# A change to a kernel

A Trainium2 kernel in raw Bass. Each change is traced through the code before it is run; then its result is given, and at the end why.

## The inputs

From the reference program:

~~~python
D_MODEL = 1024
BATCH = 1
SEQ = 256
DEPTH = 2
GRID_W = 64
CTX_LEN = 256
HEAD_DIM = 64
ROPE_THETA = 10000.0
Q_BLOCK = 128
MLA_HEADS = 8
MLA_Q_RANK = 256
MLA_KV_RANK = 128
MLA_NOPE = 64
MLA_ROPE = 32
MLA_V = 64
SWA_HEADS = 8
SWA_KV_HEADS = 2
SWA_GROUP = SWA_HEADS // SWA_KV_HEADS
WINDOW = 128
DIFF_HEADS = D_MODEL // (2 * HEAD_DIM)
D_FF = 2816
ALPHA = (2 * DEPTH) ** 0.25
BETA = (8 * DEPTH) ** -0.25
LN_EPS = 1e-5
RMS_EPS = 1e-6
NEG_INF = -1e30
N_EVEN = (DEPTH + 1) // 2
N_ODD = DEPTH // 2
EVEN_Q_SIZES = (MLA_Q_RANK, SWA_HEADS * HEAD_DIM)
EVEN_KV_SIZES = (MLA_KV_RANK, MLA_ROPE, SWA_KV_HEADS * HEAD_DIM, SWA_KV_HEADS * HEAD_DIM)
EVEN_Q_COLS = sum(EVEN_Q_SIZES)
EVEN_IN = EVEN_Q_COLS + sum(EVEN_KV_SIZES)
EVEN_OUT = MLA_HEADS * MLA_V + SWA_HEADS * HEAD_DIM
DIFF_QK_COLS = DIFF_HEADS * 2 * HEAD_DIM
ODD_IN = 3 * DIFF_QK_COLS
ODD_OUT = DIFF_HEADS * 2 * HEAD_DIM
DEPTH_2 = 1
D_MIX = 2 * D_MODEL
D_SSD = D_MIX // 2
D_SC = D_MIX - D_SSD
CHUNK = 128
def setup_inputs(seed=0):
    out = dict(first_inputs(seed))
    for name, value in second_inputs(seed + 1).items():
        if name != "x":
            out[name + "_2"] = value
    return out
def setup_inputs(seed=0):
    import zlib
    import numpy as np
    out = dict(_drawn_inputs(seed))
    spreads = {}
    factors = {'b_mod': 4.126,
     'ffn_conv_b': 6.977,
     'mla_q_norm': 8.0,
     'mla_w_qb': 3.184,
     'mla_kv_norm': 8.0,
     'swa_sink': 8.0,
     'diff_lam_q1': 3.116,
     'diff_lam_k2': 5.614,
     'diff_subln_g': 35.689,
     'sc_norm_2': 3.288,
     'norm_ffn_2': 2.896,
     'router_group_b_2': 33.216,
     'router_expert_b_2': 3.875,
     'norm_final_2': 22.785}
    for name, (base, spread) in spreads.items():
        noise = np.random.default_rng([zlib.crc32(name.encode()), seed]).standard_normal(out[name].shape)
        drawn = base * np.exp(spread * noise) if base else spread * noise
        out[name] = __import__('jax').numpy.asarray(drawn.astype(out[name].dtype))
    for name, factor in factors.items():
        out[name] = (out[name] * factor).astype(out[name].dtype)
    return out
~~~

## The kernel

This version passes the check below. Parts that the changes do not touch are left out, as marked.

~~~python
import math
from contextlib import ExitStack, nullcontext
import numpy as np
import concourse.bass as bass
from concourse import mybir
F32 = mybir.dt.float32
F32R = mybir.dt.float32r
ALU = mybir.AluOpType
ACT = mybir.ActivationFunctionType
AX = mybir.AxisListType
D = 1024
F = 2816
NF = F // 128
S = 256
# ... lines 15 to 38 left out
    at, n = {}, 0
# ... lines 40 to 48 left out
        at[name] = (n, cols)
# ... lines 50 to 52 left out
    at, n = {}, 0
# ... lines 54 to 59 left out
        at[name] = (n, cols)
# ... lines 61 to 82 left out
    at, n = const_layout()
# ... lines 84 to 123 left out
RAW = ("qb", "kvb", "mod", "modc", "eg", "eu", "ed")
FIRST_TILES = ((0, 128, "kept.qa", 0), (128, 128, "kept.qa", 1), (256, 128, "kept.kv"), (320, 96, "kept.kr"),
               (416, 128, "kept.ks"), (544, 128, "kept.vs"))
FIRST = 672
def chunk_plan():
# ... lines 129 to 137 left out
    p += [(("kvb", 0), 768)]
    for half in range(2):
        p += [(("qb", half), 768)] + [(("kvb", 1), 256)] * half
# ... lines 141 to 154 left out
        up = [(("eu", x, i), 2048) for i in range(2) for x in (e, partner(e))] if e < NP else []
# ... lines 156 to 159 left out
def ffn_plan(l):
    p = []
    for half in range(2):
        for i in range(HALF):
            f = HALF * half + i
            p.append((("gu", l, f), 2048))
# ... lines 166 to 183 left out
def host_chunk(x, key):
# ... lines 185 to 203 left out
    if kind == "kvb":
# ... lines 205 to 211 left out
    if kind == "gu":
# ... lines 213 to 251 left out
    at, n = vec_layout()
# ... lines 253 to 289 left out
    def up(self, name, *key):
        signal = name.split(".")[0]
        assert self.home.setdefault(signal, self.engine) == self.engine, name
        n = self.count[signal] = self.count.get(signal, 0) + 1
        assert self.value.setdefault((name,) + key, n) == n, (name, key)
        return (self.final[signal] if self.final else None), 1
    def at(self, name, *key):
        if not self.final:
            return None, 1
        return self.final[name.split(".")[0]], self.value[(name,) + key]
# ... lines 300 to 321 left out
def build(nc, wts, xin, meta, vecs, conds, csts, gains, out):
# ... lines 323 to 325 left out
    index = {key: n for n, (key, _) in enumerate(plan)}
    with ExitStack() as ctx:
        sb = lambda name, shape: ctx.enter_context(nc.sbuf_tensor(name, shape, F32))
        sem = lambda name: ctx.enter_context(nc.semaphore(name))
        X = sb("X", [128, 8, 512])
# ... lines 331 to 346 left out
        arena = sb("arena", [128, ARENA])
# ... lines 348 to 373 left out
        up, at = marks.up, marks.at
# ... lines 375 to 378 left out
        def B(*key):
            return ps[:, banks.of[key], :]
# ... lines 381 to 434 left out
        def act_high(e, n, ahead=3):
            for i in range(high_at[0], min(n + ahead, len(plan))):
                high_at[0] = i + 1
                if whole[i]:
                    continue
                e.wait_ge(*landed(i))
                if turn[i] >= SPLITS:
                    e.wait_ge(*at("used", chunk_of_turn[turn[i] - SPLITS]))
                e.activation(split_parts(i)[0], raw(i), ACT.Copy).then_inc(*up("high", i))
        def dve_low(e, n, ahead=2):
            short = plan[n][0][:2] == ("gu", 0) and plan[n][0][2] and n + 1 < len(plan) and plan[n + 1][0][0] == "mod"
# ... lines 446 to 452 left out
        def weights(e, n):
            if whole[n]:
                e.wait_ge(*landed(n))
                return raw(n)
            e.wait_ge(*at("low", n))
            return split_parts(n)
# ... lines 459 to 473 left out
        def four_tiles(e, cs, o, x, names, arrive, high=None):
            w = weights(e, cs[0])
# ... lines 476 to 500 left out
        def pe_mod(e, l, c):
            g, k, steps = mod_step(l, c)
            n = index["mod", l, c]
            w = weights(e, n)
# ... lines 505 to 523 left out
        def act_mod(e, l, c, ahead=3):
            g, k, steps = mod_step(l, c)
            n = index["mod", l, c]
            act_high(e, n, ahead)
            if k == steps - 1:
# ... lines 529 to 531 left out
                e.activation(mrow[:, :], B("mod", l, g), ACT.Copy).then_inc(*up("mrow", l, g))
# ... lines 533 to 568 left out
        def pe_block_mod(e, f):
            n = index["modc", f]
            w = weights(e, n)
# ... lines 572 to 578 left out
        def act_block_mod(e, f):
# ... lines 580 to 582 left out
            e.activation(mrow[:, 256 * (f % 2):256 * (f % 2) + 256], B("modc", f)[:, 0:256],
                         ACT.Copy).then_inc(*up("mrow", "block", f))
# ... lines 585 to 651 left out
        def pe_norm(e, N, between=(), warm=None):
# ... lines 653 to 659 left out
            if warm is not None:
                weights(e, warm)
# ... lines 662 to 667 left out
        def act_shift(e, N):
            e.wait_ge(*at("moments.shift_sums", N.tag))
            e.activation(N.SH, B("shift_sums", N.tag)[:, 0:N.q], ACT.Copy).then_inc(*up("shift_row", N.tag))
# ... lines 671 to 755 left out
        def act_norm(e, N, y, full=True):
# ... lines 757 to 759 left out
            if tag in ROOT_FIRST:
                c = index["dout", 3]
                act_high(e, c, next_pair(c))
# ... lines 763 to 766 left out
            for j in range(8):
# ... lines 768 to 776 left out
                e.activation(H[0][:, j, :], hb, ACT.Copy).then_inc(*up("norm_high", tag, j))
# ... lines 778 to 819 left out
        def pe_out_pair(e, key, src, arrive, n, tag):
            c = index[key + (0,)]
            bs = [bank(e, "out", key, m) for m in range(2)]
            two_tiles(e, c, weights(e, c), [ps[:, b, 0:n] for b in bs], src, key + (0,), True, (arrive,))
# ... lines 824 to 826 left out
        def pe_out(e, key, nk, src, arrive, n, mt_per, l, tag, mean=True, pair=False, between=()):
# ... lines 828 to 830 left out
            for i in range(1 if pair else 0, 8 // mt_per):
                c = index[key + (i,)]
                w = weights(e, c)
# ... lines 834 to 866 left out
        def act_out(e, key, mt_per, tag=None):
            for i in range(8 // mt_per):
                c = index[key + (i,)]
                if tag == "n11" and i == 6:
                    act_high(e, c, index["win", 1] + 1 - c)
                elif i < 8 // mt_per - 1 or tag not in ROOT_FIRST:
                    act_high(e, c, next_pair(c) if tag and i == 8 // mt_per - 1 or (tag, i) == ("n10", 1) else 3)
                if tag:
                    for j in range(i * mt_per, i * mt_per + mt_per):
                        act_out_sums(e, NORMS[tag], j)
                        if tag == "n10" and j == 2:
                            act_high(e, c, index["gu", 1, 0] + 1 - c)
# ... lines 879 to 916 left out
                    if j == 2 and tag in NORMS:
                        dve_shift(e, NORMS[tag], nxt)
        def ffn_parts(n):
            h2 = lambda a: PARTS[:, a * HALF * 512:a * HALF * 512 + HALF * n].rearrange("p (a b) -> p a b", a=HALF)
            return h2(0), h2(1)
        class Ffn:
            def __init__(self, l, n, arrive, tag):
                area(2 * HALF * 512)
                self.l, self.n, self.arrive, self.tag = l, n, arrive, tag
                self.T, self.SG = area(3, n), area(3, n)
        def pe_ffn(e, F_):
            l, n = F_.l, F_.n
            H = parts(8, n)
            for half in range(2):
                if half == 0:
                    bs = [(bank(e, "gate", l, f), bank(e, "up", l, f)) for f in range(2)]
                    if l:
                        pe_warm(e, bs[0][0], 2, split_parts(index["gu", l, 0])[0])
                    four_tiles(e, [index["gu", l, f] for f in range(2)], [[ps[:, b, 0:n] for b in bf] for bf in bs], H,
                               [("gu", l, f) for f in range(2)], ("norm_low", F_.arrive), ("norm_high", F_.arrive))
                for i in range(HALF):
                    f = HALF * half + i
                    if f < 2:
                        bg, bu = bs[f]
                    else:
                        c = index["gu", l, f]
                        w = weights(e, c)
                        bg, bu = bank(e, "gate", l, f), bank(e, "up", l, f)
                        two_tiles(e, c, w, (ps[:, bg, 0:n], ps[:, bu, 0:n]), H, ("gu", l, f), False)
                    banks.give(bg, "conv", l, f, 1)
                    banks.give(bu, "gated", l, f)
                    for m in MODS_OF.get(f, ()) if l == 0 else ():
                        pe_mod(e, 1, m)
                    if l and f == HALF + 4:
                        pe_joint_sums(e)
                pe_mod_end(e)
                pe_out(e, ("down", l, half), HALF, ffn_parts(n), lambda k: ("part_low", l, HALF * half + k), n, 1, l, F_.tag,
                       half == 1)
        def through(l, f):
            return index["gu", l, f + 2] + 1 - index["gu", l, f]
        def act_ffn(e, F_, put_off):
            l, n = F_.l, F_.n
            H2 = ffn_parts(n)
            for half in range(2):
                for i in range(HALF):
                    f = HALF * half + i
                    z = f % 3
                    c = index["gu", l, f]
                    if l == 0 or i == 0:
                        act_high(e, c, through(l, f) if f < 2 else 4 if f in MODS_OF else 3)
                    e.wait_ge(*at("tile", "gu", l, f))
                    if f >= 3:
# ... lines 969 to 980 stand in the diff
                    e.activation(H2[0][:, i, :], F_.SG[:, z, :], ACT.Copy).then_inc(*up("part_high", l, f))
                    if put_off:
                        put_off.pop(0)()
                    for m in MODS_OF.get(f, ()) if l == 0 else ():
                        act_mod(e, 1, m)
                act_out(e, ("down", l, half), 1, F_.tag if half else None)
        def dve_ffn(e, F_, gt_from, fold_next=None):
            l, n = F_.l, F_.n
            H2 = ffn_parts(n)
            nh = n // 256
            for half in range(2):
                for i in range(HALF):
                    f = HALF * half + i
                    z = f % 3
                    c = index["gu", l, f]
                    g3 = B("gate", l, f)[:, 0:n].rearrange("p (s t) -> p s t", s=nh)
                    t3 = F_.T[:, z, :].rearrange("p (s t) -> p s t", s=nh)
                    if l == 0 or i == 0:
                        dve_low(e, c, through(l, f) if f < 2 else 2)
                    e.wait_ge(*at("middle", l, f))
                    e.scalar_tensor_tensor(out=t3[:, :, 1:256], in0=g3[:, :, 0:255], scalar=V(f"cw{l}", f),
                                           in1=t3[:, :, 1:256], op0=ALU.mult, op1=ALU.add).then_inc(*up("conv", l, f, 0))
                    e.wait_ge(*at("conv", l, f, 0))
                    e.scalar_tensor_tensor(out=t3[:, :, 0:255], in0=g3[:, :, 1:256], scalar=V(f"cw{l}", 44 + f),
                                           in1=t3[:, :, 0:255], op0=ALU.mult, op1=ALU.add).then_inc(*up("conv", l, f, 1))
                    if l and i < HALF - 1:
                        dve_low(e, c, 3)
                    e.wait_ge(*at("silu", l, f))
                    e.wait_ge(*at("used", c))
                    e.tensor_tensor(F_.SG[:, z, :], F_.SG[:, z, :], B("up", l, f)[:, 0:n],
                                    ALU.mult).then_inc(*up("gated", l, f))
                    if l and f == 0:
                        dve_low(e, c, index["gu", 1, 3] + 1 - c)
                    e.wait_ge(*at("part_high", l, f))
                    e.tensor_tensor(H2[1][:, i, :], F_.SG[:, z, :], H2[0][:, i, :].bitcast(F32),
                                    ALU.subtract).then_inc(*up("part_low", l, f))
                    if l and i == HALF - 1:
                        dve_low(e, c, 3)
                    for m in MODS_OF.get(f, ()) if l == 0 else ():
                        dve_mod(e, 1, m)
                    if l and f == HALF + 2:
                        dve_joint_sums(e)
                    if l and f == HALF + 6:
                        dve_joint_copy(e)
                dve_mod_end(e)
                if half and fold_next:
                    dve_fold(e, *fold_next)
                key = ("down", l, half)
                dve_out(e, key, n, 1, l, 40, F_.tag if half else key,
                        ("y", ("down", l, 0)) if half else ("residual", gt_from))
        TMP0 = [None]
        turned_keys = []
# ... lines 1033 to 1050 left out
        QN, QM, KM, VM = area(2, 512), area(4, 512), area(4, 512), area(4, 512)
# ... lines 1052 to 1070 left out
        Qd = X[:, :, 256:512]
# ... lines 1072 to 1093 left out
        def pe_inputs(e):
            e.wait_ge(*at("cond"))
            pe_block_mod(e, 0)
            w = weights(e, index["abk", 0])
# ... lines 1098 to 1101 left out
            for k in range(8):
                c = index["abk", k // 2]
                w = weights(e, c)
# ... lines 1105 to 1141 left out
        def pe_tiles(e, c, tiles, ends=True, n=512, halfway=None):
            w = weights(e, c)
# ... lines 1144 to 1152 left out
        def act_keep(e, dst, m, name, done, n=512):
            e.wait_ge(*done)
            e.activation(dst, B(*name)[0:m, 0:n], ACT.Copy).then_inc(*up(*name))
# ... lines 1156 to 1175 left out
        def act_first_block(e, j):
# ... lines 1177 to 1184 left out
            e.activation(HP[0][:, j, :], HT[:, j % 3, :], ACT.Copy).then_inc(*up("h_high", j))
        def act_inputs(e):
            e.wait_ge(*COND)
            e.activation(scond[:, :], cond[:, 0:46], ACT.Silu).then_inc(*up("cond"))
            act_high(e, index["abk", 0], 1)
            act_block_mod(e, 0)
            for j in range(8):
# ... lines 1192 to 1194 left out
                if j % 2 == 0 and j < 6:
                    act_high(e, index["abk", j // 2 + 1], 1)
                if j == 6:
                    act_high(e, index["abq", 0], 1)
# ... lines 1199 to 1205 left out
            act_keep(e, KS[:, :], 128, ("kept.ks",), done[4])
# ... lines 1207 to 1209 left out
            act_high(e, c[1], 1)
# ... lines 1211 to 1215 left out
            for j in range(8):
                e.activation(X[:, j, :], X[:, j, :], ACT.Copy, scale=ALPHA).then_inc(*up("residual", "x", j))
            act_keep(e, QS[:, 1, :], 128, ("kept.qs", 1), at("used", c[0]))
            e.wait_ge(*at("turned.vs"))
            e.activation(VS, B("turned.vs").rearrange("p (c m) -> p c m", c=4), ACT.Copy).then_inc(*up("vs_tokens"))
# ... lines 1221 to 1237 left out
        def dve_inputs(e):
            dve_low(e, index["abk", 0], 1)
            for j in range(8):
                dve_first_block(e, j)
                if j % 2 and j < 7:
                    dve_low(e, index["abk", j // 2 + 1], 1)
            c = [index["abq", i] for i in range(2)]
            dve_low(e, c[0], 1)
            dve_low(e, c[1], 1)
            e.wait_ge(*VEC)
            e.wait_ge(*CST)
            dve_rms(e, "kept.qa", 2, RS[:, :], lambda m: QA[:, m, :], "qnorm", lambda m: QN[:, m, :])
            dve_rms(e, "kept.kv", 1, HT[:, 2, :], lambda m: KV[:, :], "kvnorm", lambda m: KV[:, :])
            dve_rope(e, ("kept.ks",), KS, 128, "cos128", "sin128", TMPA)
            dve_rope(e, ("kept.kr",), KR, 96, "cos96", "sin96", TMPA)
            e.wait_ge(*at("rope", "kept.kr"))
            for h in range(4):
                e.tensor_copy(KM[64:96, h, :], KR[64:96, :]).then_inc(*up("rope.key", h))
            for i in range(8, 12):
                dve_mod(e, 0, i)
            dve_mod_end(e)
        def pe_keys(e, w, i, h):
            b = bank(e, "keys", h)
            e.matmul(ps[:, b, :], w[:, 64 * i:64 * i + 128], KV[:, :], start=True, stop=True).then_inc(*up("key_tile", h))
            banks.give(b, "keys", h + 1)
        def act_keys(e, h):
            e.wait_ge(*at("key_tile", h))
            for s in range(2):
                e.activation(KM[0:64, (h + s) % 4, :], B("keys", h)[64 * s:64 * s + 64, :],
                             ACT.Copy).then_inc(*up("keys", h + s))
        def pe_queries(e, w, i, h):
            b = bank(e, "queries", h)
            for k in range(2):
                t = e.matmul(ps[0:96, b, :], w[:, 384 * k + 96 * i:384 * k + 96 * i + 96], QN[:, k, :], start=k == 0,
                             stop=k == 1)
            t.then_inc(*up("query_tile", h))
            banks.give(b, "queries", h)
        def act_queries(e, h):
            e.wait_ge(*at("query_tile", h))
            e.activation(QM[0:96, h % 4, :], B("queries", h)[0:96, :], ACT.Copy).then_inc(*up("queries", h))
        def dve_queries(e, h):
            dve_rope(e, ("qm", h), QM[:, h % 4, :], 96, "cos96", "sin96", TMPA, ("queries", h))
        PREPARED_AT = {0: 2, 1: 3, 3: 4, 4: 5, 6: 6, 7: 7}
        ROPED_AT = {step + 1: h for step, h in PREPARED_AT.items()}
        def turned_at(i):
            return (21, 22) if i == 23 else (23,) if i == 24 else (i - 2,) if 2 <= i < 23 else ()
        WINDOW_ROPED_AT = {6: 0, 9: 1, 10: 2, 11: 3}
        MODS_AT = {(9 if i < 9 else 13) + i: 12 + i for i in range(12)}
        def pe_prepare(e, h):
            pe_queries(e, weights(e, index["qb", h // 4]), h % 4, h)
            if h % 2 == 0:
                pe_keys(e, weights(e, index["kvb", h // 4]), h % 4, h)
        def act_prepare(e, h):
# ... lines 1291 to 1304 stand in the diff
                    pe_scores(e, i)
                if i in PREPARED_AT:
                    pe_prepare(e, PREPARED_AT[i])
                if i in MODS_AT and i > 20:
                    pe_mod(e, 0, MODS_AT[i])
                if 0 <= i - 3:
                    pe_values(e, i - 3)
                if i in MODS_AT and i <= 20:
                    pe_mod(e, 0, MODS_AT[i])
                for j in turned_at(i):
# ... lines 1315 to 1327 stand in the diff
                    act_scores(e, i)
                if i in PREPARED_AT:
                    act_prepare(e, PREPARED_AT[i])
                if 0 <= i - 4:
                    act_values_high(e, i - 4)
                for j in turned_at(i)[:1]:
                    act_turn(e, j)
                if 0 <= i - 3 < len(UNITS):
                    act_values(e, i - 3)
                for j in turned_at(i)[1:]:
                    act_turn(e, j)
                if i in MODS_AT:
                    act_mod(e, 0, MODS_AT[i])
        def dve_heads(e):
            for h in range(2):
                dve_queries(e, h)
            dve_low(e, index["qb", 1])
            for i in range(len(UNITS) + 4):
                if 0 <= i - 2 < len(UNITS):
                    dve_share(e, i - 2)
                if i in ROPED_AT and ROPED_AT[i] % 2:
                    dve_queries(e, ROPED_AT[i])
                if i < len(UNITS):
                    dve_scores(e, i)
                if 0 <= i - 4:
                    dve_values(e, i - 4)
                if i in ROPED_AT and ROPED_AT[i] % 2 == 0:
                    dve_queries(e, ROPED_AT[i])
                if i in WINDOW_ROPED_AT:
                    m = WINDOW_ROPED_AT[i]
                    dve_rope(e, ("kept.qs", m), QS[:, m, :], 128, "cos128", "sin128", TMPA)
                if i in MODS_AT and i <= 20:
                    dve_mod(e, 0, MODS_AT[i])
                for j in turned_at(i):
                    dve_turn(e, j)
                if i in MODS_AT and i > 20:
                    dve_mod(e, 0, MODS_AT[i])
                if 0 <= i - 4:
                    dve_values_low(e, i - 4)
            dve_low(e, index["kvb", 1])
            dve_mod_end(e)
        UNITS = [(kind, p, lat, qt) for kind, pairs in (("mla", range(0, 8, 2)), ("swa", range(4))) for p in pairs
                 for lat, qt in ((1, 0), (1, 1), (0, 0))]
        def heads(unit):
            kind, p = unit[:2]
            return (p, p + 1) if kind == "mla" else (p, p + 4)
        def out_tile(unit):
            return unit[1] // 2 if unit[0] == "mla" else 4 + unit[1]
        def columns(rows, j):
            n = 2 if UNITS[j][2] else 4
            return rows[:, 4 * (j % 4):4 * (j % 4) + n]
        def column(rows, j, s, q):
# ... lines 1380 to 1446 left out
            e.wait_ge(*at("max.shift", j))
            for s in range(2):
                if j >= 3:
                    e.wait_ge(*at("turned_p", j - 3, s))
                elif z == 2 and s == 0:
                    e.wait_ge(*at("rope.key", 3))
                for q in range(query_tiles(j)):
                    t = e.activation(PA3[z][s][:, n * q:n * q + n], B("scores", j, s)[:, n * q:n * q + n], ACT.Exp,
                                     bias=column(nm, j, s, q), scale=sc, accum_out=column(sm, j, s, q))
                t.then_inc(*up("exp", j, s))
            if kind == "swa":
                e.activation(columns(es, j), columns(es, j), ACT.Exp).then_inc(*up("exp", j, 2))
        def dve_share(e, j):
            c = columns(sm, j)
            if UNITS[j][0] == "swa":
                e.wait_ge(*at("exp", j, 2))
                e.tensor_tensor(c, c, columns(es, j), ALU.add).then_inc(*up("weighed.sum", j))
                e.wait_ge(*at("weighed.sum", j))
            else:
                e.wait_ge(*at("exp", j, 1))
            e.reciprocal(columns(rv, j), c).then_inc(*up("weighed.share", j))
        def act_share(e, j):
            e.wait_ge(*at("weighed.share", j))
            if j >= 2:
                e.wait_ge(*at("values", j - 2))
            for q in range(query_tiles(j)):
                t = e.activation(WIDE[j % 2][q].rearrange("p (s m) -> p s m", s=2),
                                 both_heads(rv, j, q).unsqueeze(2).to_broadcast([128, 2, 64]), ACT.Copy)
            t.then_inc(*up("exp.share", j))
        def pe_turn(e, j):
            lat = UNITS[j][2]
            for s in range(2):
                b = bank(e, "turned_p", j, s)
                e.wait_ge(*at("exp", j, s))
                for x in range(4):
                    c = 128 * x if lat else 256 * (x % 2) + 128 * (x // 2)
                    t = e.transpose(ps[:, b, 128 * x:128 * x + 128], PA3[j % 3][s][:, c:c + 128], ident)
                t.then_inc(*up("turned_p", j, s))
                banks.give(b, "p_act" if s else "p_dve", j)
        def dve_turn(e, j):
            e.wait_ge(*at("turned_p", j, 0))
            if j >= 2:
                e.wait_ge(*at("values", j - 2))
            e.tensor_copy(PTA[:, j % 2, 0, :], B("turned_p", j, 0)).then_inc(*up("p_dve", j))
        def act_turn(e, j):
            e.wait_ge(*at("turned_p", j, 1))
            if j >= 2:
                e.wait_ge(*at("values", j - 2))
            e.activation(PTA[:, j % 2, 1, :], B("turned_p", j, 1), ACT.Copy).then_inc(*up("p_act", j))
        def pe_values(e, j):
            kind, p, lat, qt = UNITS[j]
            ot = out_tile(UNITS[j])
# ... lines 1499 to 1504 stand in the diff
                for s, h in enumerate(heads(UNITS[j])):
                    v = VM[:, vt, 64 * h:64 * h + 64] if kind == "mla" else VS[:, vt, 64 * s:64 * s + 64]
                    t = e.matmul(ps[64 * s:64 * s + 64, b, 128 * qt:128 * qt + nq], v,
                                 PTA[:, j % 2, s, nq * kt:nq * kt + nq], start=kt == 0, stop=kt == nk - 1)
            t.then_inc(*up("values", j))
            if not lat or qt:
                banks.give(b, "o_unit", ot, lat)
        def pe_share(e, j):
            kind, p, lat, qt = UNITS[j]
            ot = out_tile(UNITS[j])
            b = banks.of["o", ot, lat] if lat and qt else bank(e, "o", ot, lat)
            e.wait_ge(*at("exp.share", j))
            for q in range(query_tiles(j)):
                c = 256 + 128 * (qt + q)
                e.transpose(ps[:, b, c:c + 128], WIDE[j % 2][q], ident)
        def last_of_tile(j):
            return not UNITS[j][2] or UNITS[j][3]
        def out_block(part, j):
            q0 = 0 if UNITS[j][2] else 256
            return HP[part][:, out_tile(UNITS[j]), q0:q0 + 256]
        def out_key(j):
            return out_tile(UNITS[j]), UNITS[j][2]
        def act_values(e, j):
            if last_of_tile(j):
                before = [x for x in range(j) if last_of_tile(x)]
                if before:
                    e.wait_ge(*at("o_low", *out_key(before[-1])))
                e.wait_ge(*at("values", j))
                e.activation(OT, B("o", *out_key(j))[:, 0:256], ACT.Copy).then_inc(*up("o_copy", j))
        def dve_values(e, j):
            if last_of_tile(j):
                e.wait_ge(*at("o_copy", j))
                e.tensor_tensor(OT, OT, B("o", *out_key(j))[:, 256:512], ALU.mult).then_inc(*up("o_unit", *out_key(j)))
        def act_values_high(e, j):
            if last_of_tile(j):
                e.wait_ge(*at("o_unit", *out_key(j)))
                e.activation(out_block(0, j), OT, ACT.Copy).then_inc(*up("o_high", j))
        def dve_values_low(e, j):
            if last_of_tile(j):
                e.wait_ge(*at("o_high", j))
                e.tensor_tensor(out_block(1, j), OT, out_block(0, j).bitcast(F32),
                                ALU.subtract).then_inc(*up("o_low", *out_key(j)))
        def pe_diff_inputs(e):
            b = [[bank(e, "kept.kd", 2 * i + m) for m in range(2)] for i in range(2)]
            four_tiles(e, [index["din", 4 + i] for i in range(2)], [[ps[:, x, :] for x in bi] for bi in b], HP,
                       [("kept.kd", 0), ("kept.kd", 2)], ("norm_low", "n01"), ("norm_high", "n01"))
            for h in range(4):
                banks.give(b[h // 2][h % 2], "kept.kd", h)
            pe_mod_end(e)
            for i in range(2, 4):
                c = index["din", 4 + i]
# ... lines 1556 to 1558 left out
            for i in range(4):
                n = index["din", 8 + i]
                w = weights(e, n)
# ... lines 1562 to 1582 left out
        def act_diff_inputs(e):
            put_off = [lambda j=j: act_residual(e, N01, X, j, 256) for j in range(8)]
            act_high(e, index["din", 4])
            for i in range(4):
                c = index["din", 4 + i]
                if i != 1:
                    act_high(e, c)
# ... lines 1590 to 1596 left out
            for i in range(4):
                n = index["din", 8 + i]
                act_high(e, n)
                for c in range(0, 4, 2):
                    e.wait_ge(*(at("used", n) if c else at("tile", "vd", i)))
                    e.activation(Vd[:, c:c + 2, 256 * i:256 * i + 256], B("vd", i, c).rearrange("p (c n) -> p c n", c=2),
                                 ACT.Copy).then_inc(*up("vd", i, c))
            for i in range(4):
                c = index["din", i]
                act_high(e, c)
                for m in range(2):
                    h = 2 * i + m
                    act_keep(e, Qd[:, h, :], 128, ("kept.qd", h), at("used", c) if m else at("tile", "kept.qd", h), 256)
# ... lines 1610 to 1616 left out
            act_high(e, index["dout", 0], 2)
        def dve_diff_inputs(e):
# ... lines 1619 to 1627 left out
            for i in range(4):
# ... lines 1629 to 1637 left out
                for m in range(2):
                    if i or m:
                        rope("kept.qd", Qd, 2 * i + m - 1)
            dve_diff_scale(e, 1)
            dve_diff_scores(e, 2)
            dve_rope(e, ("kept.qd", 7), Qd[:, 7, :], 128, "cos128", "sin128", TMPD, tm=SQ1)
# ... lines 1644 to 1685 left out
                t.then_inc(*up("spread", h))
                banks.give(b, "od_unit", h)
        def act_diff(e):
            act_diff_turn(e, 1)
            act_diff_scores(e, 3)
            act_diff_values(e, 0)
            for i in range(4, 7):
                act_diff_scores(e, i)
                act_diff_turn(e, i - 2)
                act_diff_values(e, i - 3)
            act_diff_scores(e, 7, (0,))
            act_diff_turn(e, 5)
            act_diff_scores(e, 7, (1,))
            act_diff_turn(e, 6)
            act_diff_values(e, 4)
            act_diff_values(e, 5)
            e.activation(small[:, 127:128], EPS6, ACT.Sqrt)
            act_diff_values(e, 6)
            act_head_root(e, 0)
            act_diff_turn(e, 7)
            act_diff_values(e, 7)
            act_head_root(e, 1)
            for h in range(8):
                e.wait_ge(*at("od_unit", h))
                e.activation(OD[0][:, h, :], Qd[:, h, :], ACT.Copy).then_inc(*up("od_high", h))
        def act_diff_turn(e, j):
            if j >= 2:
                e.wait_ge(*at("diff_values", j - 2))
            for qt in range(2):
                e.wait_ge(*at("diff_turned", j, qt))
                e.activation(*diff_turned(j, qt), ACT.Copy).then_inc(*up("diff_p", j, qt))
        def part_of(rows, part):
            return rows[:, :, HEADS[part][0]:HEADS[part][-1] + 1]
        def head_sums(part):
            return part_of(B("head_sums", part)[:, 0:16].rearrange("p (q h) -> p q h", q=2), part)
        def dve_head_limit(e, part):
            w, z = part_of(weight, part), part_of(share[:, 0, :, :], part)
            e.scalar_tensor_tensor(out=w, in0=z, scalar=1e-6, in1=z, op0=ALU.mult,
                                   op1=ALU.mult).then_inc(*up("diff_weighed.limit", part))
            e.wait_ge(*at("head_sum", HEADS[part][-1]))
            e.wait_ge(*at("diff_weighed.limit", part))
            e.tensor_tensor(w, w, head_sums(part), ALU.add).then_inc(*up("diff_weighed.square", part))
        def act_head_root(e, part):
            w = part_of(weight, part)
            e.wait_ge(*at("diff_weighed.square", part))
            e.activation(w, w, ACT.Sqrt).then_inc(*up("root.head", part))
        def dve_head_weight(e, part):
            w = part_of(weight, part)
            e.wait_ge(*at("root.head", part))
            e.reciprocal(w, w).then_inc(*up("diff_weighed.head", part))
        def dve_diff(e):
            e.tensor_scalar(sg, V("subln"), 1.0 - LAM_INIT, None, ALU.mult).then_inc(*up("diff_weighed.gain"))
# ... lines 1738 to 1749 stand in the diff
                    dve_low(e, index["dout", 1], 1)
            for h in range(9):
                if h < 8:
                    if h == 1:
                        dve_head_limit(e, 1)
                    if h == 2:
                        dve_head_weight(e, 1)
                    e.wait_ge(*at("spread", h))
                    e.scalar_tensor_tensor(out=Qd[:, h, :], in0=Qd[:, h, :], scalar=sg, in1=B("spread", h)[:, 0:256],
                                           op0=ALU.mult, op1=ALU.mult).then_inc(*up("od_unit", h))
                if h:
# ... lines 1761 to 1766 stand in the diff
                for a in range(2):
                    b = bank(e, "diff_scores", j, 2 * qt + a)
                    e.matmul(ps[:, b, :], Qd[64 * a:64 * a + 64, j, 128 * qt:128 * qt + 128], Kd[64 * a:64 * a + 64, j, :],
                             start=True, stop=True).then_inc(*up("diff_scores", j, 2 * qt + a))
                    banks.give(b, "diff_exp", j, 2 * qt + a)
        def dve_diff_scores(e, j):
            c0 = 4 * (j % 3)
            for i in range(4):
                e.wait_ge(*at("diff_scores", j, i))
                e.tensor_reduce(mx[:, c0 + i:c0 + i + 1], B("diff_scores", j, i), AX.X,
                                ALU.max).then_inc(*up("diff_max", j, i))
            e.wait_ge(*at("diff_max", j, 3))
            e.tensor_scalar(nm[:, c0:c0 + 4], mx[:, c0:c0 + 4], -0.125, None, ALU.mult).then_inc(*up("diff_max.shift", j))
        def act_diff_scores(e, j, qts=(0, 1)):
            c0, z = 4 * (j % 3), j % 3
            e.wait_ge(*at("diff_max.shift", j))
            for qt in qts:
                for a in range(2):
                    i = 2 * qt + a
                    if j >= 3:
                        e.wait_ge(*at("diff_turned", j - 3, qt))
                    e.activation(P3[z][:, qt, :] if a else PAD[:, z, qt, :], B("diff_scores", j, i), ACT.Exp,
                                 bias=nm[:, c0 + i:c0 + i + 1], scale=0.125,
                                 accum_out=share[:, a, qt, j:j + 1]).then_inc(*up("diff_exp", j, i))
        def dve_diff_scale(e, j):
            z = j % 3
            r, c = rv[:, 2 * z:2 * z + 2], es[:, 2 * z:2 * z + 2]
            e.wait_ge(*at("diff_exp", j, 3))
            e.reciprocal(r, share[:, 1, :, j]).then_inc(*up("diff_weighed.share", j, 0))
            e.wait_ge(*at("diff_weighed.share", j, 0))
            e.wait_ge(*at("lam"))
            e.scalar_tensor_tensor(out=c, in0=r, scalar=lm[:, 5:6], in1=share[:, 0, :, j], op0=ALU.mult,
                                   op1=ALU.mult).then_inc(*up("diff_weighed.share", j, 1))
            e.wait_ge(*at("diff_weighed.share", j, 1))
            for qt in range(2):
                e.scalar_tensor_tensor(out=PAD[:, z, qt, :], in0=P3[z][:, qt, :], scalar=c[:, qt:qt + 1],
                                       in1=PAD[:, z, qt, :], op0=ALU.mult, op1=ALU.add).then_inc(*up("diff_weighed", j, qt))
        def pe_diff_turn(e, j):
            for qt in range(2):
                b = bank(e, "diff_turned", j, qt)
                e.wait_ge(*at("diff_weighed", j, qt))
                for kt in range(4):
                    t = e.transpose(ps[:, b, 128 * kt:128 * kt + 128], PAD[:, j % 3, qt, 128 * kt:128 * kt + 128], ident)
                t.then_inc(*up("diff_turned", j, qt))
                banks.give(b, "diff_p", j, qt)
        def diff_turned(j, qt):
            return PTD[:, j % 2, :, 128 * qt:128 * qt + 128], B("diff_turned", j, qt).rearrange("p (a q) -> p a q", a=4)
        def pe_diff_values(e, h):
            b = bank(e, "od", h)
            e.wait_ge(*at("diff_p", h, 1))
            for kt in range(4):
                t = e.matmul(ps[:, b, 0:256], Vd[:, kt, 128 * h:128 * h + 128], PTD[:, h % 2, kt, :], start=kt == 0,
                             stop=kt == 3)
            t.then_inc(*up("diff_values", h))
            banks.give(b, "od", h)
# ... lines 1822 to 1831 left out
        def act_diff_values(e, h):
            e.wait_ge(*at("od", h))
            if h:
                e.wait_ge(*at("head_sum", h - 1))
            e.activation(SQ1, Qd[:, h, :], ACT.Square).then_inc(*up("diff_exp.square", h))
# ... lines 1837 to 1943 left out
        def pe_win(e):
# ... lines 1945 to 1950 left out
            for i in range(12):
                c = index["win", i]
                if i > 1:
                    weights(e, c)
# ... lines 1955 to 1967 left out
        def act_win(e):
# ... lines 1969 to 1980 left out
            e.activation(R[:, :, 0:16], MT.rearrange("p (a b) -> p a b", a=8), ACT.Copy).then_inc(*up("joined"))
            for j in range(4, 6):
                act_joined(e, j)
            for j in range(8):
                e.wait_ge(*at("normed", "mix", j))
                e.activation(YP[0][:, j, :], UB[:, j, :], ACT.Copy).then_inc(*up("u_high", j))
                if j < 2:
                    act_joined(e, j + 6)
            for i in range(12):
                act_high(e, index["win", i])
# ... lines 1991 to 2071 left out
        def act_sc_tile(e, f):
            x, part = divmod(f, 3)
            if part == 0:
                e.wait_ge(*win_done(24 + f))
                e.activation(YC[:, x, :], B("win", 24 + f)[:, LATENT], ACT.Copy).then_inc(*up("sc_gate.kept", x))
            elif part == 1:
# ... lines 2078 to 2080 left out
                e.activation(CG[:, x % 2, 14:NT], B("win", 24 + f)[:, 14:NT], ACT.Copy).then_inc(*up("sc_gate", x))
# ... lines 2082 to 2140 left out
        def act_sc_norm(e, first, last):
            for x in range(first, last + 1):
                e.wait_ge(*at("sc_unit", x))
                e.activation(YCP[0][:, x, :], YC[:, x, :], ACT.Copy).then_inc(*up("yc_high", x))
# ... lines 2145 to 2342 left out
        def pe_second_half(e):
            for i in range(12):
                c = index["win", 12 + i]
                weights(e, c)
# ... lines 2347 to 2354 left out
        def act_second_half(e):
            act_high(e, index["win", 12])
            act_win_tiles(e, (22, 23))
            for i in range(12):
# ... lines 2359 to 2364 left out
                if i < 11:
                    act_high(e, index["win", 13 + i])
# ... lines 2367 to 2385 left out
        def act_last_tiles(e):
# ... lines 2387 to 2389 left out
            act_high(e, index["wout", 1, 0])
# ... lines 2391 to 2407 left out
        def pe_wout(e):
            early = [(m, k) for k in range(6) for m in range(2)]
            late = [(m, k) for m in range(2) for k in (6, 7)]
            for i in range(4):
                weights(e, index["wout", 1, i])
# ... lines 2413 to 2434 left out
            for i in range(4):
                weights(e, index["wout", 0, i])
# ... lines 2437 to 2471 left out
        def act_turned(e, g):
# ... lines 2473 to 2478 left out
            for c in range(2):
                e.activation(UT[0][:, c, group_columns(c, g)], turned(c, g), ACT.Copy).then_inc(*up("gathered_act.high", c, g))
            for c in range(2):
                e.activation(RT[:, c, group_columns(c, g)], turned(c, g), ACT.Copy).then_inc(*up("gathered_act.kept", c, g))
# ... lines 2483 to 2500 left out
        def act_wout(e):
            act_last_tiles(e)
            for i in range(3):
                act_high(e, (index["wout", 1, 1], index["wout", 1, 2], index["wout", 1, 3])[i])
                for x in range(2 * i, 2 * i + 2 if i < 2 else 8):
                    e.wait_ge(*at("ys_unit", x))
                    e.activation(YSP[0][:, x, :], YS[:, x, :], ACT.Copy).then_inc(*up("ys_high", x))
            for i in range(4):
                act_high(e, index["wout", 0, i])
# ... lines 2510 to 2726 left out
        def act_xg(e, q):
            for j in (0, 2):
                e.wait_ge(*at("gather", q, j))
                for i in range(2):
                    t = e.activation(XG[:, 1 - q % 2, 2 * j + i, :], B("gather", q, j)[:, 256 * i:256 * i + 256], ACT.Copy,
# ... lines 2732 to 2739 left out
        def pe_slot_weights(e, q):
            b = bank(e, "gather.weights", q)
# ... lines 2742 to 2746 left out
            t.then_inc(*up("gather.weights", q))
            banks.give(b, "gathered_dve.weights", q)
# ... lines 2749 to 2756 left out
        def dve_slot_weights(e, q):
            e.wait_ge(*at("gather.weights", q))
            e.tensor_copy(CW[:, 2 * q:2 * q + 2, :], B("gather.weights", q)[:, 0:4].rearrange("p (a b) -> p a b", a=2)).then_inc(*up("gathered_dve.weights", q))
            e.wait_ge(*at("gathered_dve.weights", q))
            e.tensor_tensor(CR[:, 2 * q:2 * q + 2], CW[:, 2 * q:2 * q + 2, 0], CW[:, 2 * q:2 * q + 2, 1],
                            ALU.mult).then_inc(*up("gathered_dve.scales", q))
        def act_pt(e, p):
# ... lines 2764 to 2766 left out
            e.activation(PT[:, p % 4, :], B("gather.turn", p)[:, 0:NL], ACT.Copy).then_inc(*up("gathered_act.pt", p))
# ... lines 2768 to 2794 left out
        def act_other(e, kind, p, i):
# ... lines 2796 to 2802 left out
            if (kind, p, i) in LAST:
                e.wait_ge(*at("used.pair", q - 2))
                for n in range(2):
                    e.wait_ge(*half_of_last[2 * i + n])
                    e.activation(OTHER[q % 2][:, 1024 * n:1024 * n + 1024], m[:, bass.ds(v + a + 1024 * n, 1024)],
                                 ACT.Copy).then_inc(*up("other", q, n))
# ... lines 2809 to 2812 left out
            e.activation(OTHER[q % 2], m[:, bass.ds(v + a, SLOT)], ACT.Copy).then_inc(*up("other", q))
# ... lines 2814 to 2915 left out
        def act_silu(e, p):
# ... lines 2917 to 2919 left out
            if p % 2 == 0:
                e.wait_ge(*at("gathered_dve.weights", p // 2))
            e.activation(SGE, B("eg", p), ACT.Silu, scale=CW[:, p, 1:2]).then_inc(*up("expert_silu", p))
        def act_y(e, p):
            if p:
                e.wait_ge(*at("scatter", p - 1, 3))
            for n in range(2):
                e.wait_ge(*(at("tile", "ey") if p == NP - 1 and n == 0 else at("used.pair", chunk_step("ed", p, 1))))
                e.activation(Y[0][:, 512 * n:512 * n + 512], B("ey", p, n), ACT.Copy).then_inc(*up("y_high", p, n))
# ... lines 2929 to 3127 left out
        def act_last_norm(e):
# ... lines 3129 to 3136 left out
            for n in range(2):
                e.wait_ge(*at("gathered_dve.gained", n, 1))
                o = LAST_OUT[:, 1, 512 * n:512 * n + 512]
                e.activation(o, o, ACT.Copy, scale=last_rstd[:, 1:2]).then_inc(*up("root.out", n))
# ... lines 3141 to 3159 left out
        def tensor_program(e):
            pe_inputs(e)
            pe_heads(e)
# ... lines 3163 to 3225 left out
        whole_free = {("kvb", 0): ("key_tile", 2), ("qb", 0): ("query_tile", 3), ("qb", 1): ("query_tile", 7),
                      ("kvb", 1): ("key_tile", 6)}
# ... lines 3228 to 3232 left out
        def beside_free(c):
            if c in MODS_FIRST:
                return at("o_low", *out_key(len(UNITS) - 1))
            if c in MODS_LAST:
                return at("used", index["gu", 0, NF - 1])
            if c in MODS_DIFF:
                return at("used", index["din", 3]) if c < MODS_DIFF[2] else at("diff_scores", 7, 3)
            return at("used", index["mod", 1, c - 4]) if c < MODS_LATE[2] else at("diff_values", 7)
# ... lines 3241 to 3323 left out
        for engine, program in (("PE", tensor_program), ("ACT", scalar_program), ("DVE", vector_program),
                                ("SP", sync_program), ("POOL", pool_program)):
# ... lines 3326 to 3342 left out
            run("PE", tensor_program, e)
# ... lines 3344 to 3368 left out
~~~

## The check

Each version is built for the chip and then run in the instruction-level simulator with its race detector on. The run must end, and the outputs must be finite and agree with the reference within bounds. A version can fail by a data race, a semaphore race, a deadlock, NaN or inf, wrong values, a read of memory that it has not written, or a refusal by the build. The simulator fills memory that was never written with NaN and refuses most reads of bytes that still belong to an earlier tile. The race detector takes semaphore waits and drains, with what follows from them, as order. Queue order serves between TensorE's matmuls and transposes, except in the row-tile case below; on another engine it does not order a compute instruction's write after an earlier compute instruction's read, whatever the distance. It also counts as data races, when nothing orders them, two engines on one PSUM bank and 32-partition quadrant, reads included; two matmuls from different row tiles of one tiling mode into one bank and quadrant; and two Pool instructions in which different Q7 cores both read or both write the same 16 partitions, the cores being counted from each operand's start partition. A wait on an engine's compute instruction covers its earlier compute instructions. Most reads of SBUF or PSUM bytes last written under another tensor's name are refused, padding included.

## Change 1, to the kernel above

~~~diff
--- before.py
+++ after.py
@@ -969,12 +969,14 @@
                         e.wait_ge(*at("silu", l, f - 3))
                     e.activation(F_.T[:, z, :], B("gate", l, f)[:, 0:n], ACT.Identity, scale=V(f"cw{l}", 22 + f),
                                  bias=V(f"cb{l}", f)).then_inc(*up("middle", l, f))
+                    if l and f == 0:
+                        act_high(e, c, index["gu", 1, 3] + 1 - c)
                     e.wait_ge(*at("conv", l, f, 1))
                     if f >= 3:
                         e.wait_ge(*at("part_low", l, f - 3))
                     e.activation(F_.SG[:, z, :], F_.T[:, z, :], ACT.Silu).then_inc(*up("silu", l, f))
-                    if l:
-                        act_high(e, c, 4 if f else index["gu", 1, 3] + 1 - c)
+                    if l and f:
+                        act_high(e, c, 4)
                     e.wait_ge(*at("gated", l, f))
                     if half and i == 0:
                         e.wait_ge(*at("used", index["down", l, 0, 7]))
@@ -1291,14 +1293,22 @@
             act_queries(e, h)
             if h % 2 == 0:
                 act_keys(e, h)
-        def pe_heads(e):
-            w = weights(e, index["kvb", 0])
-            for k in range(4):
+        def pe_value_tiles(e, w, ks):
+            for k in ks:
                 b = bank(e, "vm", k)
                 e.matmul(ps[:, b, :], KV[:, 128 * k:128 * k + 128], w[:, 256:768], start=True,
                          stop=True).then_inc(*up("vm_tile", k))
                 banks.give(b, "vm", k)
+        def act_value_tiles(e, ks):
+            for k in ks:
+                e.wait_ge(*at("vm_tile", k))
+                e.activation(VM[:, k, :], B("vm", k), ACT.Copy).then_inc(*up("vm", k))
+        def pe_heads(e):
+            w = weights(e, index["kvb", 0])
+            pe_value_tiles(e, w, (0, 1))
             for i in range(len(UNITS) + 3):
+                if i == 3:
+                    pe_value_tiles(e, w, (2, 3))
                 if 0 <= i - 3:
                     pe_share(e, i - 3)
                 if i < len(UNITS):
@@ -1315,13 +1325,13 @@
                     pe_turn(e, j)
             pe_mod_end(e)
         def act_heads(e):
-            for k in range(4):
-                e.wait_ge(*at("vm_tile", k))
-                e.activation(VM[:, k, :], B("vm", k), ACT.Copy).then_inc(*up("vm", k))
+            act_value_tiles(e, (0, 1))
             act_high(e, index["qb", 0])
             act_high(e, index["qb", 1])
             act_high(e, index["kvb", 1])
             for i in range(len(UNITS) + 4):
+                if i == 3:
+                    act_value_tiles(e, (2, 3))
                 if 0 <= i - 2 < len(UNITS):
                     act_share(e, i - 2)
                 if i < len(UNITS):
@@ -1499,6 +1509,8 @@
             b = banks.of["o", ot, lat]
             e.wait_ge(*at("p_dve", j))
             e.wait_ge(*at("p_act", j))
+            if j == 0:
+                e.wait_ge(*at("vm", 3))
             nk, nq = (4, 128) if lat else (2, 256)
             for kt in range(nk):
                 vt = kt if lat else kt + 2
@@ -1738,12 +1750,14 @@
             for i in range(3, 11):
                 if 1 < i - 2 < 8:
                     dve_diff_scale(e, i - 2)
+                if i == 3:
+                    dve_od(e, 0)
                 if i < 8:
                     dve_diff_scores(e, i)
                 elif i == 8:
                     dve_low(e, index["dout", 0], 1)
-                e.wait_ge(*at("diff_values", i - 3))
-                e.tensor_copy(Qd[:, i - 3, :], B("od", i - 3)[:, 0:256]).then_inc(*up("od", i - 3))
+                if i > 3:
+                    dve_od(e, i - 3)
                 if i == 9:
                     dve_head_limit(e, 0)
                     dve_head_weight(e, 0)
@@ -1761,6 +1775,9 @@
                     e.wait_ge(*at("od_high", h - 1))
                     e.tensor_tensor(OD[1][:, h - 1, :], Qd[:, h - 1, :], OD[0][:, h - 1, :].bitcast(F32),
                                     ALU.subtract).then_inc(*up("od_low", h - 1))
+        def dve_od(e, h):
+            e.wait_ge(*at("diff_values", h))
+            e.tensor_copy(Qd[:, h, :], B("od", h)[:, 0:256]).then_inc(*up("od", h))
         def pe_diff_scores(e, j):
             e.wait_ge(*at("rope", "kept.qd", j))
             for qt in range(2):
~~~

### Trace

1. The hunks in order.
 - `act_ffn`: for l=1, f=0 the `act_high` through gu 1 3 moves ahead of the `conv` wait. Split slots are touched.
 - `pe_value_tiles`/`act_value_tiles`: the four vm matmuls and copies become helpers. They read KV and the kvb 0 weights, write banks `vm`, and write VM[:, k, :].
 - `pe_heads`: tiles 0 and 1 stay before the loop; tiles 2 and 3 move to the top of i=3.
 - `act_heads`: the same split, with copies 2 and 3 ahead of `act_share(1)`.
 - `pe_values`: j=0 also waits for `vm` 3.
 - `dve_diff`/`dve_od`: the od 0 copy moves ahead of `dve_diff_scores(3)`; later ones keep their place.

2. FFN hunk. Can the earlier `act_high` block the conv that ACT awaits next? For l=1 the call at i==0 with lookahead 3 has already done gu 1 0 to gu 1 2, so the new call adds gu 1 3. It waits for its DMA and for `used` of the chunk SPLITS turns earlier. PE forms tiles 0 and 1 in `four_tiles` from norm_low, norm_high and the split weights, before any silu. DVE's conv 0 needs `middle` 0, which ACT issues just before the new call. If the older chunk is gu 1 0 or gu 1 1, its `used` needs nothing from silu 0. If it is gu 1 2, PE needs two more banks beyond the four of tiles 0 and 1, and the previous version could not rely on silu 0 for those either unless banks were exhausted. SPLITS is left out. Nothing printed closes a cycle here, and the slot is still guarded by `at("used", chunk_of_turn[turn[i] - SPLITS])`.

3. Removed block in `act_heads`. Formerly all VM copies preceded every `p_act`, so PE's `e.wait_ge(*at("p_act", j))` covered VM. Now `act_turn(0)` falls at i=2, because `turned_at(2)` gives (0,), and copies 2 and 3 come at i=3. Does values 0 read VM 2 and 3 too early? Unit 0 is (mla, 0, 1, 0), so nk=4 and vt runs 0..3. The new `e.wait_ge(*at("vm", 3))` stands before those matmuls. A wait on an ACT compute instruction covers its earlier compute instructions, so VM 0..3 are ordered. Units 1 and up follow on PE's in-order queue, behind the same wait.

4. Does i=3 deadlock? PE at i=3 issues vm 2 and 3 first. Their banks come from earlier users: scores of units 0..2 (released by exp, ACT at i≤2), turned_p 0 (p_dve and p_act, both at i=2), and queries/keys 2 and 3 (ACT at i=0 and 1). All of these precede ACT's i=3 wait for `vm_tile` 2. ACT then copies 2 and 3, and only later waits for `weighed.share` 1. PE's values 0 comes after scores 3 and the share transposes; it waits for vm 3, already early in ACT's i=3. No cycle arises among the printed lines.

5. KV. Is it alive at i=3? `pe_keys` for h=6 reads `KV[:, :]` at i=6 (PREPARED_AT[6] = 6), so the buffer has to survive past i=3 anyway. That operand is sound.

6. The other operand, w. `weights(e, index["kvb", 0])` returns `raw(n)` when `whole[n]`. RAW contains "kvb", and `whole_free` keys it, so w is the raw DMA buffer itself and not a split copy. When may that buffer be refilled? The printed line is `whole_free = {("kvb", 0): ("key_tile", 2), ...`.
 Run the loop in the new version:
 - Before the loop: vm 0 and 1 read w[:, 256:768].
 - i=0: PREPARED_AT[0]=2, so `pe_keys` for h=2 reads w[:, 128:256] and increments `key_tile` 2.
 - i=1: prepare 3, odd, so there is no key tile.
 - i=2: no entry in PREPARED_AT.
 - i=3: `pe_value_tiles(e, w, (2, 3))` reads w[:, 256:768] twice more.
 In the old order all four vm matmuls preceded h=2, so key_tile 2 was truly the last read of the chunk, and waiting for it covered PE's earlier instructions. Now two reads come after the release.

7. Could something else hold the refill back past i=3? The companion releases are query_tile 3 (i=1) for qb 0, query_tile 7 (i=7) for qb 1 and key_tile 6 (i=6) for kvb 1. If the next occupant of the kvb 0 bytes also spans qb 1's bytes, its wait on query_tile 7 would order it after i=3. `raw`, the slot layout, and the sync program are left out, so this cannot be settled from print. If chunks have slots of their own, the refill is gated by key_tile 2 alone. The table gives each chunk its separate release at its last former reader, which fits reuse governed by that entry. No line in the diff changes it to `vm_tile` 3. PE at i=3 sits behind scores 1 to 3 and turn 0, which need exp 0, so there is ample time between release and the late reads. A DMA after key_tile 2 has no order against them in either direction: PE does not recheck the buffer, since w was taken once before the loop. The Trainium skill's DMA page ("DMA: Bandwidth & Descriptors") says the wait happens on the issuing sequencer before dispatch; nothing delays the transfer further for a later reader.

8. Which failure shows first? The DMA writes bytes that PE reads as moving operand with no wait between: a data race. Wrong V tiles for token blocks 2 and 3 would follow as wrong values, but the detector comes first. The columns 256:768 are two thirds of the 768-column chunk, so a refill of that slot as wide as the chunk covers them.

9. od hunk. `dve_od(e, 0)` waits for diff_values 0, which needs diff_p 0 and so diff_weighed 0; both precede the loop's scores 3. The copy writes Qd[:, 0, :], last read by scores 0, which preceded exp 0 and turn 0. ACT runs `act_diff_scores(e, 3)` before `act_diff_values(e, 0)`, so it now waits through DVE for od 0, and od 0 needs only PE. PE's ordering of values 0 against scores 3 or 4 is left out. One way to a cycle would be PE wanting a bank released by exp 3 before values 0; print does not show that. The moved copy keeps its wait and its name, and `od` still counts upward from 0.

10. Weighing. The FFN move, the VM wait and the od move each hold on the printed lines. The late vm 2 and 3 matmuls read the raw kvb 0 buffer after `("kvb", 0): ("key_tile", 2)` has released it. The forecast is a data race between the refilling DMA and those PE reads. The doubt is the unseen slot layout, which might tie the refill to a later release.

Verdict before the run: it fails with a data race (chance of passing: 25 in 100).

### Result

The version passed the check. It also gave the right result on a Trainium2 chip.

## Why change 1 passed

A near version failed with a data race:

~~~text
RaceCondition: Single-core race (core 0)
READ(arena) without proper synchronization with prior op WRITE(arena) which is Activation instruction #77, but this READ is only synchronized with Activation instructions through #76.
Prior Instruction I-881 : ACT Activation wait:S[vm_tile]>=3 out=[dt.float32@arena_set+9728:[[16800, 128], [1, 512]]] in=[dt.float32@ps_set+1024:[[4096, 128], [1, 512]], 0, 1, 0] func=ActivationFunctionType.Copy  update:S[vm]++1
[cut]
~~~

From that version to this one:

~~~diff
--- before.py
+++ after.py
@@ -1510,4 +1510,6 @@
             e.wait_ge(*at("p_dve", j))
             e.wait_ge(*at("p_act", j))
+            if j == 0:
+                e.wait_ge(*at("vm", 3))
             nk, nq = (4, 128) if lat else (2, 256)
             for kt in range(nk):
~~~

The split of the value tiles is the easiest place to break. `act_turn(e, 0)` comes at i=2, because `turned_at(2)` is `(0,)`, while `act_value_tiles(e, (2, 3))` comes at i=3. So `p_act` 0 no longer covers VM 2 and 3, although unit 0 reads vt 0 to 3. The added `e.wait_ge(*at("vm", 3))` closes this. It waits for the last VM copy, and by the check's rule a wait on an engine's compute instruction covers its earlier compute instructions. Later units follow on PE behind that wait.

The near version lacks exactly those two lines. Its message names Activation #77, `wait:S[vm_tile]>=3`, which is the copy of tile k=2. The read was synchronized only through #76. That is likely the `p_act` 0 copy, the last ACT instruction of i=2. The reader is not named; it is likely the kt=2 matmul of `pe_values(e, 0)`.

The wait closes no cycle in the printed lines. PE issues tiles 2 and 3 at the top of its i=3, before `pe_values(e, 0)`, and ACT copies them before its `act_share(e, 1)`.

The late reads of `w[:, 256:768]` ran without a race report. Which line orders the refill of that buffer is not printed, so the pass shows only that no such race was met.

The trace in hindsight. Steps 7, 8 and 10 went wrong. Step 7 said the refill "cannot be settled from print", yet step 8 declared "a data race" and step 10 built the forecast on it. `("kvb", 0): ("key_tile", 2)` shows a release that may precede the late reads. It does not show which transfer reuses those bytes, or when it is issued. Step 7 also put PE's late tiles behind "scores 1 to 3", but `pe_value_tiles(e, w, (2, 3))` stands before `pe_scores(e, 3)` at i=3, so only scores 1 and 2, prepare 3 and turn 0 lie between the release and those reads. Step 6 also took `whole[n]` as true from `RAW` and `whole_free`; the definition of `whole` is not printed. The suspicion was worth raising, but it was open and should have been weighed as open.

The place that did fail in the near version was closed correctly in step 3: `turned_at(2)`, the moved copies and the new wait on `vm` 3. That printed reasoning, with the deadlock check of step 4, pointed to a pass.

Step 2 has a small slip: the earlier call uses `through(l, f)` for f=0, not the default lookahead of 3. By its definition `through(l, 0)` reaches gu 1 2, so the chunks that step 2 lists stand.

To carry over. When producer copies are moved behind an instruction whose semaphore used to cover them for a reader, check that the first reader still has a wait, or a drain, that covers the last moved copy. An early release entry for a buffer is a suspicion until the transfer that reuses its bytes is identified.
